# A change to a kernel

A Trainium2 kernel in raw Bass. Each change is traced through the code before it is run; then its result is given, and at the end why.

## The inputs

From the reference program:

~~~python
D_MODEL = 1024
BATCH = 1
SEQ = 512
DEPTH = 2
HEAD_DIM = 64
ROPE_THETA = 10000.0
EPS = 1e-6
N_MIXERS = 2
DIL_GROUPS = ((128, 1), (512, 4), (2048, 16))
N_DIL_GROUPS = len(DIL_GROUPS)
DIL_HEADS = D_MODEL // HEAD_DIM
DIL_WIDTH = DIL_HEADS * HEAD_DIM
DIL_IN = 3 * N_DIL_GROUPS * DIL_WIDTH + DIL_WIDTH
DIFF_HEADS = D_MODEL // HEAD_DIM // 2
DIFF_QK_DIM = HEAD_DIM
DIFF_V_DIM = 2 * HEAD_DIM
DIFF_WIDTH = DIFF_HEADS * DIFF_V_DIM
DIFF_QK_WIDTH = 2 * DIFF_HEADS * DIFF_QK_DIM
DIFF_IN = 2 * DIFF_QK_WIDTH + 2 * DIFF_WIDTH
Q_BLOCK = 128
N_DIL_LAYERS = (DEPTH + 1) // 2
N_DIFF_LAYERS = DEPTH // 2
MEM_LEN = 256
MIX_WIDTH = D_MODEL
ML_HEADS = 4
ML_WIDTH = MIX_WIDTH // 2
ML_HD = ML_WIDTH // ML_HEADS
ML_CHUNK = 64
RG_WIDTH = MIX_WIDTH - ML_WIDTH
RG_BLOCKS = 4
RG_BW = RG_WIDTH // RG_BLOCKS
RG_CONV = 4
RG_C = 8.0
IN_COLS = 4 * ML_WIDTH + 2 * ML_HEADS + 2 * RG_WIDTH
SW_HEADS = 16
SW_KV_HEADS = 4
SW_HD = D_MODEL // SW_HEADS
SW_WINDOW = 128
X_HEADS = 4
def setup_inputs(seed=0):
    out = dict(first_inputs(seed))
    for name, value in second_inputs(seed + 1).items():
        if name != "x":
            out[name + "_2"] = value
    return out
def setup_inputs(seed=0):
    import zlib
    import numpy as np
    out = dict(_drawn_inputs(seed))
    spreads = {}
    factors = {'diff_lambda_q2': 3.062,
     'diff_lambda_k2': 8.0,
     'ev_conv_b_2': 3.679,
     'ev_rg_ba_2': 8.0,
     'ev_rg_bx_2': 8.0,
     'od_sinks_2': 3.437,
     'g_mix_post_2': 4.487,
     'g_x_pre_2': 4.908,
     'g_x_post_2': 4.224,
     'g_mem_2': 3.17,
     'g_ff_pre_2': 4.633,
     'g_ff_post_2': 4.893}
    for name, (base, spread) in spreads.items():
        noise = np.random.default_rng([zlib.crc32(name.encode()), seed]).standard_normal(out[name].shape)
        drawn = base * np.exp(spread * noise) if base else spread * noise
        out[name] = __import__('jax').numpy.asarray(drawn.astype(out[name].dtype))
    for name, factor in factors.items():
        out[name] = (out[name] * factor).astype(out[name].dtype)
    return out
~~~

## The kernel

This version passes the check below. Parts that the changes do not touch are left out, as marked.

~~~python
import math
from contextlib import ExitStack
import numpy as np
import concourse.bass as bass
from concourse import mybir
F32 = mybir.dt.float32
F32R = mybir.dt.float32r
BF16 = mybir.dt.bfloat16
I32 = mybir.dt.int32
ALU = mybir.AluOpType
ACT = mybir.ActivationFunctionType
AX = mybir.AxisListType.X
S = 512
D = 1024
P = 128
KT = D // P
# ... lines 17 to 42 left out
PHASE_TILES = [("dil", 80), ("dil_out", 8), ("diff", 32), ("diff_out", 8), ("ev", 25), ("ev_out", 8),
               ("x0", 24), ("x0_out", 8), ("ff0", 64), ("sw", 12), ("sw_out", 8),
               ("x1", 24), ("x1_out", 8), ("ff1", 64)]
FF_FORMS = 64 + 3 * STRASSEN
BASE, FIRST_LOAD = {}, {}
_at, _load = 0, 0
for _n, _c in PHASE_TILES:
    BASE[_n], FIRST_LOAD[_n] = _at, _load
    _at += FF_FORMS if _n in ("ff0", "ff1") else _c
# ... lines 52 to 62 left out
GAINS_POST = {"dil": 0, "diff": 1, "ev": 2, "sw": 3, "x0": 4, "x1": 5, "ff0": 6, "ff1": 7}
def build(nc, x, mem, positions, tiles, cols, post, consts, masks, maskd_in, rgw, out, upto="all"):
    ctx = ExitStack()
    with ctx:
# ... lines 67 to 73 left out
        F = sb("F", [P, KT, S])
        uh = sb("uh", [P, KT, S], F32R)
        ul = sb("ul", [P, KT, S], F32R)
# ... lines 77 to 137 left out
        uh_ready = sem("uh_ready")
        u_ready = sem("u_ready")
# ... lines 140 to 170 left out
        class Count:
            def __init__(self):
                self.n = {}
            def get(self, key):
                return self.n.get(key, 0)
            def add(self, key, k=1):
                self.n[key] = self.n.get(key, 0) + k
                return self.n[key]
# ... lines 179 to 191 left out
        def load_of(n):
            return n - 3 * STRASSEN * ((n >= BASE["ff0"] + FF_FORMS) + (n >= BASE["ff1"] + FF_FORMS))
# ... lines 194 to 197 left out
        for n in range(BASE["x0"]):
            comes_to(n, n % 2)
        for l, first in ((0, BASE["x0"]), (1, BASE["sw"])):
# ... lines 201 to 232 left out
        UNIT = {"dil": 0, "diff": 32, "ev": 64, "x0": 80, "sw": 96, "x1": 128}
        AUX = {"dil": 0, "diff": 72, "ev": 96, "sw": 100}
        READY = {"dil": 0, "diff": 24, "ev": 32, "sw": 36}
        LIN = {"dil": 0, "diff": 80, "ev": 112, "x0": 137, "sw": 153, "x1": 165}
# ... lines 237 to 281 left out
        xv = wk(6144, 2048).rearrange("p (t n) -> p t n", t=2)
        def xq_hi(m): return work_parts[:, 8192 + 512 * m:8704 + 512 * m]
        def xq_lo(m): return work_parts[:, 512 * m:512 * m + 512]
        def xsm(k): return wk(14336 + 256 * (k % 3), 256)
        def xpt(k): return wk(12288 + 256 * (k % 2), 256)
        def sraw(a): return wk(512 * (a % 2))
        def svt(a): return wk(12288 + 512 * (a - 2))
        def skp(a): return wk(1024 + 1024 * a)
        def skm(a): return wk(1536 + 1024 * a)
        def sk(l, m): return (skp if l % 2 == m else skm)(l // 2)[64 * m:64 * m + 64, :]
        def sq_(t): return wk(3072 + 512 * t)
        sv = wk(7168, 1024).rearrange("p (t n) -> p t n", t=TT)
        def ssm(k): return wk(8192 + 512 * (k % 3)).rearrange("p (c n) -> p c n", c=2)
        def spt(k): return wk(13312 + 512 * (k % 2))
        stmp = wk(10240)
        scos, ssin, sang, srr = eA
        srot = wk(11264)
        YF = wk(8192, 4096).rearrange("p (t n) -> p t n", t=TT)
        def hidden(f): return F[:, 4 * (f % 2):4 * (f % 2) + 4, :]
        hid_hi7, hid_lo7 = F_parts[:, 0:4, :], F_parts[:, 4:8, :]
        def hs(a): return wk(7168 + 512 * (a % 2))
        def rows_hi(i): return forms[:, 2 * i, :].rearrange("p (k n) -> p k n", k=2)
        def rows_lo(i): return forms[:, 2 * i + 1, :].rearrange("p (k n) -> p k n", k=2)
        def rows_sum(i): return wk(1024 * i + 512).rearrange("p (k n) -> p k n", k=2)
        def half_sum(a): return wk(12288 + 1024 * a, 1024).rearrange("p (t n) -> p t n", t=2)
        def quarter_sum(t, nb): return YF[:, 2 * t:2 * t + 2, 512 * nb:512 * nb + 512]
        yms, yrms, yinv = stat[:, 28:32], stat[:, 8:12], stat[:, 12:16]
        rms, inv = stat[:, 16:20], stat[:, 20:24]
        ynms, nms = stat[:, 60:64], stat[:, 4:8]
        yhms = stat[:, 40:44]
        hroot, hnms = stat[:, 12:16], stat[:, 16:20]
        ycor, cor = stat[:, 24:28], stat[:, 56:60]
        def negmax(u): return stat[:, 32 + 2 * (u % 2):34 + 2 * (u % 2)]
        def den(u): return stat[:, 36 + 2 * (u % 2):38 + 2 * (u % 2)]
        rden = stat[:, 40:42]
        def frden(p): return stat[:, 20 + 4 * p:24 + 4 * p]
        def rdn(u): return stat[:, 56 + 2 * (u % 2):58 + 2 * (u % 2)]
        def fden(p): return stat[:, 48 + 4 * p:52 + 4 * p]
        lqk = stat[:, 44:46]
        nsink = stat[:, 108:124]
        dspare, spare = stat[:, 124:125], stat[:, 125:126]
        c8, nc8 = stat[:, 80:84], stat[:, 84:88]
        hba, hbx = stat[:, 88:92], stat[:, 92:96]
        tmp16 = stat[:, 96:104]
        subcol, lam2, neglam = stat[:, 104:105], stat[:, 105:107], stat[:, 107:108]
        def col(name, k=0, n=1):
            return colv[:, COLS[name] + k:COLS[name] + k + n]
        junk = wk(15360, 1024)
        ones4 = esm(0)
        emax, extra = stat[:, 0:16], stat[:, 16:32]
        def sinkx(u): return stat[:, 44 + 2 * (u % 2):46 + 2 * (u % 2)]
# ... lines 333 to 338 stand in the diff
            return (MOVED_MEM if mem else MOVED) if begun else PLAIN
        def mem_banks(banks):
            return banks[4:] + banks[:4]
        def half_ps(half, k, banks=PLAIN):
            return PS[:, banks[4 * half + 2 * (k // 4) + k % 2], k % 4 // 2 * 256:k % 4 // 2 * 256 + 256]
        def early(heads):
            first = [(0, t, k) for k in range(heads) for t in range(3)] + [(0, 3, k) for k in range(heads)]
            return first + [(0, t, k) for k in range(heads, 7) for t in range(TT)]
        SW_EARLY = [(0, t, k) for k in range(6) for t in (2, 0, 1)] + [(0, 3, k) for k in range(6)]
        SW_EARLY += [(0, t, 6) for t in range(TT)] + [(1, 2, 0), (1, 2, 1)] + [(0, t, 7) for t in range(TT)]
        EV_EARLY = [(0, t, k) for k in range(7) for t in range(TT)] + [(1, 2, k) for k in range(6)]
        EV_EARLY += [(0, t, 7) for t in range(TT)]
        DIL_EARLY = early(7) + [(1, 0, 0), (1, 0, 1)] + [(0, t, 7) for t in range(TT)]
        DIFF_EARLY = [(0, t, k) for k in range(2) for t in range(2)] + [(0, 2, 0), (0, 2, 1)] + early(6)[6:15]
        DIFF_EARLY += [(0, 3, k) for k in range(4)] + [(0, t, 5) for t in range(3)] + [(0, 3, 4), (0, 3, 5)]
        DIFF_EARLY += [(1, 0, k) for k in range(4)] + [(0, t, 6) for t in range(TT)]
        DIFF_EARLY += [(1, 0, 4), (1, 0, 5)] + [(0, t, 7) for t in range(TT)]
        DIL_BANKS = ((SB0, SB1), (OB, XB))
        def fo_bank(p): return (OB, TB1)[p]
        def o_bank(k): return (OB, XB)[k % 2]
        def sw_bank(k): return SB0 if k >= 24 else (SB0, 0)[k % 2]
        xn = wk(8192, 4096).rearrange("p (t n) -> p t n", t=TT)
        Y0 = {"x0": 20, "sw": 36, "x1": 44}
        FF_Y0 = [0, 57]
        REGION = (2, 6, 4, 2, 4, 6, 4)
        REGION_FREE = (-3, -1, 0, 1, 3, 2, 5)
        block = ctx.enter_context(nc.Block())
        @block.sync
        def _(sp):
            def load(n, s, again=True, at=None):
                at = n if at is None else at
                src = tiles[at] if isinstance(at, int) else tiles[bass.ds(at, 1)].rearrange("a p n -> (a p) n")
                for h in range(2):
                    hc = slice(512 * h, 512 * h + 512)
                    if again:
                        sp.wait_ge(lo_ready, n * 2 + (h - 3))
                    sp.dma_start(raw[:, s, hc], src[:, hc]).then_inc(loaded[s][h], 16)
            def load_ahead(n):
                s, _ = raw_loads[n]
                at = n - BASE["x0"]
                for h in range(2):
                    hc = slice(512 * h, 512 * h + 512)
                    if at in (2, 3):
                        sp.wait_ge(exp_ready, UNIT["ev"] + 16)
                    else:
                        sp.wait_ge(lo_ready, 2 * (n - (2 if at < 2 else 4)) + h + 1)
                    sp.dma_start(raws[s][:, hc], tiles[load_of(n)][:, hc]).then_inc(loaded[s][h], 16)
            def ff_loads(l):
                b, at = BASE[f"ff{l}"], FIRST_LOAD[f"ff{l}"]
                for q, g in enumerate(FF_GROUPS):
                    for j in range(4):
# ... lines 390 to 437 left out
                    for s in range(2):
                        load(i * 2 + (first + s), (load_of(first) + s) % 2, at=i * 2 + (first - back + s))
                if (end - first) % 2:
                    load(end - 1, load_of(end - 1) % 2, at=load_of(end - 1))
            loads(BASE["diff_out"] + 5, BASE["x0"])
            for n in range(BASE["x0"], BASE["ff0"]):
                load_ahead(n)
            ff_loads(0)
            b = BASE["sw"]
            for m in range(5):
                load_ahead(b + m)
            for m in range(12):
                if m >= 6:
                    swap_halves(sraw(m), m, LIN["sw"] + m + 1)
                load_ahead(b + m + 5)
                if m >= 6:
                    continue
                if m in (2, 3):
                    sp.wait_ge(aux_taken, AUX["sw"] + m - 1)
                    for at in (0, 64):
                        sp.dma_start(skm(m - 2)[64 - at:128 - at, :], skp(m - 2)[at:at + 64, :])\
                            .then_inc(keys_mirrored[m - 2], 16)
                else:
                    swap_halves(sraw(m), m, LIN["sw"] + m + 1)
            for n in range(b + 17, BASE["ff1"]):
                load_ahead(n)
            ff_loads(1)
            sp.wait_ge(out_done, 16 * TT)
        @block.gpsimd
        def _(pool):
            def rest(n, slot, src, weights=None):
                for h in range(2):
                    hc = slice(512 * h, 512 * h + 512)
                    pool.wait_ge(hi_ready, n * 2 + (h + 1))
                    if weights is not None and h == 0:
                        pool.wait_ge(probs_ready, weights)
                    nc.gpsimd.tensor_tensor(w_of(wl, slot)[:, hc], src[:, hc], w_of(wh, slot)[:, hc].bitcast(F32),
                                            ALU.subtract).then_inc(lo_ready, 1)
            with pool.Fori(0, N_D // D_TILES) as i:
                for j in range(D_TILES):
                    rest(i * D_TILES + j, j % D_RING, raws[j % 2])
            def rests(first, end):
                turns = (end - first) // G_RING
                if turns:
                    with pool.Fori(0, turns) as i:
                        for j in range(G_RING):
                            rest(i * G_RING + (first + j), slot_of(first + j), raw_of_tile(first + j))
                for n in range(first + turns * G_RING, end):
                    rest(n, slot_of(n), raw_of_tile(n))
            def ff_rests(l):
                for n in range(BASE[f"ff{l}"], BASE[f"ff{l}"] + FF_FORMS):
# ... lines 489 to 501 stand in the diff
            c = Count()
            def three(out, hi_w, lo_w, hi_x, lo_x, start, stop, w_is_lhs=True, goes_on=False):
                for m, (w, v) in enumerate(((hi_w, hi_x), (hi_w, lo_x), (lo_w, hi_x))):
                    a, b = (w, v) if w_is_lhs else (v, w)
                    last = nc.tensor.matmul(out, a, b, start=start and m == 0, stop=stop and m == 2,
                                            skip_group_check=goes_on)
                return last
            def feature_tile(n, slot, bank, lin, width=S, first_u=None, taken=lin_evac, leaves=False, at=0):
                wait(pe, taken, lin - 1)
                for k in range(KT):
                    if k % 4 == 0:
                        pe.wait_ge(lo_ready, n * 2 + (k // 4 + 1))
                    if first_u is not None:
                        pe.wait_ge(u_ready, first_u + max(k, 2) + 1)
                    ks = slice(k * P, (k + 1) * P)
                    last = three(PS[:, bank, 0:width], w_of(wh, slot)[:, ks], w_of(wl, slot)[:, ks],
                                 uh[:, k, at:at + width], ul[:, k, at:at + width], k == 0, k == KT - 1)
                    if leaves and k < KT - 1:
                        last.then_inc(rows_read, 1)
                last.then_inc(tile_used, 1)
            def half_transposes(half, banks=PLAIN):
                for t in range(2):
                    pe.wait_ge(xn_ready, c.add("xn"))
                    for k in (0, 2, 1, 3, 4, 6, 5, 7):
                        last = nc.tensor.transpose(half_ps(half, k, banks)[:, t * P:(t + 1) * P],
                                                   xn[:, 2 * half + t, k * P:(k + 1) * P], ident)
                        if t == 1 and k % 4 >= 2:
                            last.then_inc(tr_ready, 1)
                return 8 * (c.add("u") - 1)
            def half_tiles(n, half, u0, banks, parts=[(m, 0, KT) for m in range(4)]):
                cs = slice(256 * half, 256 * half + 256)
                for m, k0, k1 in parts:
                    slot = slot_of(n + m)
                    for k in range(k0, k1):
                        if half == 0 and k % 4 == 0:
                            pe.wait_ge(lo_ready, (n + m) * 2 + k // 4 + 1)
                        if m == 0:
                            pe.wait_ge(u_ready, u0 + max(k, 2) + 1)
                        ks = slice(k * P, (k + 1) * P)
                        last = three(PS[:, banks[m], cs], w_of(wh, slot)[:, ks], w_of(wl, slot)[:, ks],
                                     uh[:, k, cs], ul[:, k, cs], k == 0, k == KT - 1)
                    if half:
                        last.then_inc(tile_used, 1)
            def first_tiles(n, u0, taken=y_copied, evacuated=None, banks=PLAIN):
                half_tiles(n, 0, u0, banks, [(0, 0, KT), (1, 0, KT), (2, 0, KT), (3, 0, 4)])
                pe.wait_ge(taken, c.get("out") if evacuated is None else evacuated)
                u1 = half_transposes(1, banks)
                half_tiles(n, 0, u0, banks, [(3, 4, KT)])
                half_tiles(n, 1, u1, banks)
            def scores(U, parts, ahead=1):
                wait(pe, max_ready, U + 1 - ahead)
# ... lines 553 to 565 left out
            def tok_block(n, slot0, K, banks, u0=None, free=None, rows=None, t0=0):
                xh, xl = rows or (uh, ul)
                for j in range(K // 2):
                    slot = (slot0 + j) % G_RING
                    for t, b in enumerate(banks):
                        if free is not None and j == 0:
                            wait(pe, y_evac, free(t))
                        for kk in range(2):
# ... lines 574 to 576 left out
                            if u0 is not None and t == 0:
                                pe.wait_ge(u_ready, u0 + k + 1)
# ... lines 579 to 604 left out
            def begin(n, u0, pieces, banks=MOVED):
                for nb, t, k in pieces:
                    at = n + 4 * nb
                    slot, ts, ws = slot_of(at + k // 2), slice(t * P, (t + 1) * P), slice(k % 2 * 512, k % 2 * 512 + 512)
                    if nb or t in (0, 2):
                        pe.wait_ge(lo_ready, 2 * at + k + 1)
                        pe.wait_ge(u_ready, u0 + k + 1)
                    ins = three(PS[:, banks[4 * nb + t], :], w_of(wh, slot)[:, ws], w_of(wl, slot)[:, ws], uh[:, k, ts],
                                ul[:, k, ts], k == 0, k == KT - 1, w_is_lhs=False)
# ... lines 614 to 617 left out
            def out_projection(name, begun=0, mem=False, free=None):
# ... lines 619 to 626 left out
                def piece(t, j):
                    slot, ts = slot_of(n + j), slice(t * P, (t + 1) * P)
                    for kk in range(2):
                        k, ws = 2 * j + kk, slice(kk * 512, kk * 512 + 512)
                        last = three(PS[:, banks[4 + t], :], w_of(wh, slot)[:, ws], w_of(wl, slot)[:, ws], uh[:, k, ts],
                                     ul[:, k, ts], k == 0, k == KT - 1, w_is_lhs=False)
                    return last
                def turn_rows():
                    pe.wait_ge(y_copied, c.get("out") - 4)
# ... lines 636 to 860 left out
            def attend(name, units, between=None, tiles=None):
# ... lines 862 to 868 left out
                def unit_scores(n):
# ... lines 870 to 875 left out
                    if units[n].get("keys") is not None:
                        pe.wait_ge(units[n]["keys"], 32)
                    scores(U + n, units[n]["scores"], ahead=1 if n == 0 else units[n].get("ahead", 2))
# ... lines 879 to 981 left out
            def cross(l, u0):
# ... lines 983 to 990 left out
                pe.wait_ge(y_copied, c.get("out"))
# ... lines 992 to 1087 left out
            if on("ff0"):
                u_sw = mlp(0, cross(0, u_mem))
            if on("sw"):
# ... lines 1091 to 1100 left out
                def quarter(n):
# ... lines 1102 to 1107 left out
                    for k in (2 * q, 2 * q + 1):
                        ks = slice(k * P, (k + 1) * P)
                        last = three(PS[:, XB, :], w_of(wh, slot)[:, ks], w_of(wl, slot)[:, ks],
                                     uh[:, k, :], ul[:, k, :], k == 0, k == KT - 1)
# ... lines 1112 to 1145 left out
            if on("ff1"):
                mlp(1, cross(1, out_projection("sw_out", 2, True)))
        @block.scalar
        def _(act):
# ... lines 1150 to 1187 left out
            def norm_hi(gain, nt):
                for k in range(KT):
                    act.wait_ge(tr_ready, c.add("tr"))
                    nc.scalar.activation(uh[:, k, 0:nt * P], PS[:, k, 0:nt * P], ACT.Identity,
                                         scale=col(gain[0], gain[1] + k)).then_inc(uh_ready, 1)
                c.add("u", KT)
            def half_hi(gain, half, banks=PLAIN):
                for k in range(KT):
                    if k % 4 < 2:
                        act.wait_ge(tr_ready, c.add("tr"))
                    else:
                        act.wait_ge(u_ready, c.get("u") + k - 1)
                    nc.scalar.activation(uh[:, k, 256 * half:256 * half + 256], half_ps(half, k, banks), ACT.Identity,
                                         scale=col(gain[0], gain[1] + k)).then_inc(uh_ready, 1)
                c.add("u", KT)
            def split_input(k0, k1):
                for k in range(k0, k1):
                    nc.scalar.activation(uh[:, k, :], F[:, k, :], ACT.Copy).then_inc(uh_ready, 1)
            def split_read_rows(k0, k1):
                for k in range(k0, k1):
                    act.wait_ge(rows_read, c.get("rows") + k + 1)
                    nc.scalar.activation(uh[:, k, :], F[:, k, :], ACT.Copy).then_inc(uh_ready, 1)
# ... lines 1210 to 1475 left out
            if on("ev"):
                b = BASE["ev"]
                def ev_tile(m):
# ... lines 1479 to 1484 left out
                    elif m < 9:
                        take(b + m, F[:, m - 1, :], m % 2)
# ... lines 1487 to 1494 left out
                    else:
                        act.wait_ge(tile_used, b + m + 1)
                        nc.scalar.activation(F[:, m // 4 - 3, :], PS[:, m % 2, :], ACT.Tanh, scale=0.5)\
# ... lines 1498 to 1509 left out
                def head_hi(p0, p1):
                    for p in range(p0, p1):
                        act.wait_ge(rows_read, c.get("rows") + min(p + 1, KT - 1))
                        nc.scalar.activation(uh[:, p, :], F[:, EV_HEADS[p], :], ACT.Copy).then_inc(uh_ready, 1)
# ... lines 1514 to 1543 left out
                        nc.scalar.drain().then_inc(act_step, 1)
                    if m == 8:
                        act.wait_ge(pe_step, c.add("pe"))
                        nc.scalar.activation(emax, PS[:, 4, 0:16], ACT.Copy, scale=-1.0)
                        nc.scalar.activation(extra, PS[:, 4, 16:32], ACT.Exp, scale=-1.0)
                        nc.scalar.drain().then_inc(act_step, 1)
                    if m in RG_AFTER:
                        rg_start(RG_AFTER.index(m))
                    if m - 1 in RG_AFTER:
                        rg_root(RG_AFTER.index(m - 1))
                    if m == 10:
                        act.wait_ge(dve_step, 4)
                    if m >= 10:
                        ml_exps(m - 10)
                    if m >= 12:
                        ml_pt(m - 12)
                b = BASE["ev_out"]
                ml_exps(15)
                head_hi(3, 4)
                split_g(b + 3)
                head_hi(4, 6)
                ml_pt(13)
                act.wait_ge(y_taken, 16 + 3)
                head_hi(6, 7)
                ml_pt(14)
                split_g(b + 4)
                ml_pt(15)
                split_g(b + 5)
                split_g(b + 6)
                act.wait_ge(y_taken, 16 + 4)
                head_hi(7, 8)
                c.add("rows", KT - 1)
                ask_gain("ev")
            if on("ev_out"):
                out_projection("ev_out", ("g_mem", 0), 0, begun=6)
            def cross(l):
                name = f"x{l}"
                b = BASE[name]
                for m in range(8):
                    split_g(b + m + 3)
                    take(b + m, xk_hi(m), KEYS[m], width=MEM)
                c.add("bank", 2)
                act.wait_ge(h_tile, c.add("h", TT))
                for t in range(TT):
                    norm_squares(H, [t], waits=False)
                    split_g(b + 11 + t)
                half_hi(("g_x_pre", 8 * l), 0, CROSS)
                for m in range(15, 20):
                    split_g(b + m)
                half_hi(("g_x_pre", 8 * l), 1, CROSS)
                def ex(k):
                    exps(UNIT[name] + k, [(xsm(k), negmax(k)[:, 0:1], den(k)[:, 0:1])])
# ... lines 1596 to 1601 stand in the diff
                        nc.scalar.activation(ssin, ssin, ACT.Sin)
                        nc.scalar.activation(scos, scos, ACT.Sin)
                        nc.scalar.drain().then_inc(act_step, 1)
# ... lines 1605 to 1611 stand in the diff
                        row = 2 * (k // 4 - 1) + k % 2
                        act.wait_ge(y_taken, Y0[name] + 4 * (row // 2) + 4)
                        split_input(row, row + 1)
                ask_gain(name)
                act.wait_ge(y_taken, Y0[name] + 16)
                if on(name + "_out"):
                    out_projection(name + "_out", ("g_ff_pre", 8 * l), rows=6)
            def mlp(l):
                b, f0, h0 = BASE[f"ff{l}"], 32 * l, (7 * STRASSEN + 4) * l
                ask_gain(f"ff{l}")
                def rows(f, i, src, added=None):
                    if f:
                        act.wait_ge(tile_used, b + FF_AT[f"d{f - 1}"] + i + 1)
                    if added is None:
                        act.wait_ge(hid_sq, f0 + 4 * f + 4)
                    else:
                        act.wait_ge(rows_added, 4 * (STRASSEN * l + f) + added)
                    nc.scalar.activation(rows_hi(i), src, ACT.Copy).then_inc(hid_hi, 1)
                def hid(f, j):
                    act.wait_ge(tile_used, b + FF_AT[f"u{f}"] + j + 1)
                    nc.scalar.activation(hs(j), PS[:, j if f == 0 else j % 2, :], ACT.Relu).then_inc(ff_taken, 1)
                    if f > 1 and j == 0:
                        act.wait_ge(hid_ready, h0 + 7 * f - 7)
                    nc.scalar.drain()
                    nc.scalar.activation(hidden(f)[:, j, :], hs(j), ACT.Square).then_inc(hid_sq, 1)
                hid(0, 0)
                for j in range(3):
                    split_g(b + 4 + j)
                    hid(0, j + 1)
                for f in range(STRASSEN):
                    h, d = hidden(f), b + FF_AT[f"d{f}"]
                    split_g(d - 1)
                    rows(f, 0, h[:, 0:2, 0:256])
                    rows(f, 1, rows_sum(1), 1)
                    rows(f, 2, rows_sum(2), 3)
                    rows(f, 3, h[:, 2:4, 0:256])
                    rows(f, 4, rows_sum(4), 2)
                    rows(f, 5, rows_sum(5), 4)
                    rows(f, 6, h[:, 2:4, 256:512])
                    for i in range(10):
                        if i < 4:
                            hid(f + 1, i)
                        split_g(d + i)
                        if f == STRASSEN - 1 and i == 5:
                            act.wait_ge(hid_ready, h0 + 7 * STRASSEN)
                            act.wait_ge(hid_sq, f0 + 32)
                            for k in range(4):
                                nc.scalar.activation(hid_hi7[:, k, :], hidden(7)[:, k, :], ACT.Copy)\
                                    .then_inc(hid_hi, 1)
                split_g(b + FF_FORMS - 1)
                c.add("bank", 3)
                def square(t):
# ... lines 1664 to 1673 left out
            if on("x0"):
                cross(0)
            if on("ff0"):
                mlp(0)
            if on("sw"):
# ... lines 1679 to 1685 left out
                def ex(k):
                    w = P if k % 4 == 0 else 2 * P
                    act.wait_ge(max_ready, UNIT["sw"] + k + 1)
                    for m in range(2):
                        nc.scalar.activation(ssm(k)[:, m, 0:w], ssm(k)[:, m, 0:w], ACT.Exp, scale=-1.0,
                                             bias=negmax(k)[:, m:m + 1], accum_out=den(k)[:, m:m + 1])
                        nc.scalar.activation(sinkx(k)[:, m:m + 1], negmax(k)[:, m:m + 1], ACT.Exp,
                                             bias=col("sinks", 2 * (k // 4) + m))
                    nc.scalar.drain().then_inc(exp_ready, 1)
                def split_heads(k):
                    heads = {20: (0, 1), 21: (1, 3), 22: (3, 4), 23: (4, 5), 26: (5, 6), 30: (6, 7)}.get(k)
# ... lines 1697 to 1699 left out
                    for h in range(*heads):
                        act.wait_ge(rows_read, c.get("rows") + h + 1)
                        nc.scalar.activation(uh[:, h, :], F[:, h, :], ACT.Copy).then_inc(uh_ready, 1)
                ex(0)
                for k in range(32):
                    if k < 31:
                        ex(k + 1)
# ... lines 1707 to 1723 left out
            if on("ff1"):
                mlp(1)
        @block.vector
        def _(dve):
# ... lines 1728 to 1761 left out
            def norm_lo(gain, nt=TT):
                for k in range(KT):
                    dve.wait_ge(uh_ready, c.add("uh"))
                    v.scalar_tensor_tensor(ul[:, k, 0:nt * P], PS[:, k, 0:nt * P], col(gain[0], gain[1] + k),
                                           uh[:, k, 0:nt * P].bitcast(F32), ALU.mult, ALU.subtract)\
                        .then_inc(u_ready, 1)
            def half_lo(gain, half, banks=PLAIN):
                for k in range(KT):
                    dve.wait_ge(uh_ready, c.add("uh"))
                    cs = slice(256 * half, 256 * half + 256)
                    v.scalar_tensor_tensor(ul[:, k, cs], half_ps(half, k, banks), col(gain[0], gain[1] + k),
                                           uh[:, k, cs].bitcast(F32), ALU.mult, ALU.subtract).then_inc(u_ready, 1)
            def last_tokens(scaled, gain, mem_of=None, again=False, banks=PLAIN):
                at = c.get("rms")
# ... lines 1776 to 1798 left out
            def last_blocks(added, times_gain, gain):
                at = c.get("rms")
# ... lines 1801 to 1819 left out
            def split_lo(k0, k1):
                for k in range(k0, k1):
                    dve.wait_ge(uh_ready, c.add("uh"))
                    v.tensor_tensor(ul[:, k, :], F[:, k, :], uh[:, k, :].bitcast(F32), ALU.subtract)\
                        .then_inc(u_ready, 1)
# ... lines 1825 to 1832 left out
            def out_projection(gain, mem_of=None, again=False, begun=False, rows=2):
                banks = out_banks(begun, mem_of is not None)
                if not begun:
                    split_lo(rows, KT)
# ... lines 1837 to 1865 left out
            def sw_turned(dst):
                v.tensor_tensor(dst, stmp, dst, ALU.subtract)
# ... lines 1868 to 1872 left out
            def turn(dst, src, a, n_lin, n_swap, tmp, by_residue=False, between=None):
# ... lines 1874 to 1884 left out
                v.tensor_tensor(dst, tmp, dst, ALU.subtract)
# ... lines 1886 to 1903 left out
            def setup():
                dve.wait_ge(act_step, 1)
                v.tensor_tensor(tmp16[:, 0:4], tmp16[:, 0:4], tmp16[:, 4:8], ALU.add)
                v.tensor_tensor(neglam, lam2[:, 1:2], lam2[:, 0:1], ALU.subtract)
# ... lines 1908 to 1924 left out
            def dil_result(A, ap):
                dve.wait_ge(pv_done, A * 4 + 4)
                dst = F[:, A, :] if isinstance(A, int) else \
                    F[:, bass.ds(A, 1), :].rearrange("p a n -> p (a n)")
# ... lines 1929 to 1959 left out
            def dil_last(A, par):
# ... lines 1961 to 1963 left out
                split_lo(2, 3)
                dil_max(A, 1)
                dil_weights(A, 0)
                split_lo(3, 4)
                dil_weights(A, 1)
                dil_max(A, 2)
                split_lo(4, 6)
                dil_max(A, 3)
                dil_weights(A, 2)
                split_lo(6, 7)
# ... lines 1974 to 1981 left out
            split_lo(0, 2)
# ... lines 1983 to 1985 left out
            split_lo(7, KT)
# ... lines 1987 to 2009 left out
            def diff_result(A, p):
                dve.wait_ge(head_tr, A + 1)
                dst = F[:, A, :] if isinstance(A, int) else \
                    F[:, bass.ds(A, 1), :].rearrange("p a n -> p (a n)")
# ... lines 2014 to 2061 left out
            def last_max(L, A):
                if isinstance(L, int) and L == 7:
                    split_lo(0, 1)
                diff_max(A, 3)
                if isinstance(L, int) and L == 7:
                    split_lo(1, 2)
            def diff_last():
# ... lines 2069 to 2072 left out
                split_lo(2, 3)
                diff_weights(7, 1, 0)
                diff_max(7, 1)
                split_lo(3, 4)
                diff_weights(7, 1, 1)
                diff_max(7, 2)
                def weights_2_max_3():
                    split_lo(4, 5)
                    diff_weights(7, 1, 2)
                    diff_max(7, 3)
                    split_lo(5, 6)
# ... lines 2084 to 2088 left out
                split_lo(6, 7)
# ... lines 2090 to 2092 left out
                split_lo(7, KT)
# ... lines 2094 to 2104 left out
            if on("ev"):
# ... lines 2106 to 2120 left out
                def gelu(q):
                    dve.wait_ge(lin_evac, L0 + 6 + q)
                    v.tensor_tensor(gel, F[:, 4 + q, :], F[:, 4 + q, :], ALU.mult)
# ... lines 2124 to 2126 left out
                    v.tensor_tensor(gel, gel, F[:, 4 + q, :], ALU.mult)
                    v.drain().then_inc(gelu_arg, 1)
                def rg_gates(q):
# ... lines 2130 to 2139 left out
                    v.scalar_tensor_tensor(F[:, 4 + q, :], rh, 1.0, F[:, 4 + q, :], ALU.add, ALU.mult)
                def rg_scan(q):
# ... lines 2142 to 2146 left out
                    v.scalar_tensor_tensor(F[:, 4 + q, :], F[:, 4 + q, :], 0.5, rh, ALU.mult, ALU.mult)
                    v.drain().then_inc(rg_dve, 1)
                def ml_rows():
# ... lines 2150 to 2157 left out
                    v.tensor_tensor(gtmp[0][64:68, :], gif[64:68, :], gtmp[0][64:68, :], ALU.subtract)
# ... lines 2159 to 2163 left out
                    v.tensor_tensor(gtmp[1][0:4, :], gif[0:4, :], gtmp[0][0:4, :], ALU.subtract)
# ... lines 2165 to 2196 left out
                def ml_result(h):
                    dve.wait_ge(pv_done, UNIT["ev"] + 4 * h + 4)
                    v.scalar_tensor_tensor(F[:, h, :], F[:, h, :], 1.0, PS[:, 6, :], ALU.add, ALU.mult)
                    v.drain().then_inc(y_taken, 1)
                def head_lo(p0, p1):
                    for p in range(p0, p1):
                        dve.wait_ge(uh_ready, c.add("uh"))
                        v.tensor_tensor(ul[:, p, :], F[:, EV_HEADS[p], :], uh[:, p, :].bitcast(F32), ALU.subtract)\
                            .then_inc(u_ready, 1)
# ... lines 2206 to 2255 left out
            def angles():
                v.tensor_copy(sang, pos[:, :])
                step()
                v.tensor_scalar(sang, sang, freq, None, ALU.mult)
                for dst, turn, quarter in ((ssin, 0.0, 0.0), (scos, 0.25, math.pi / 2)):
                    step()
                    v.tensor_scalar(srr, sang, 1.0 / (2 * math.pi), turn, ALU.mult, ALU.add)
                    step()
                    v.tensor_scalar(srr, srr, 12582912.0, -12582912.0, ALU.add, ALU.add)
                    step()
                    v.scalar_tensor_tensor(dst, srr, -6.28125, sang, ALU.mult, ALU.add)
                    step()
                    v.scalar_tensor_tensor(dst, srr, -(2 * math.pi - 6.28125), dst, ALU.mult, ALU.add)
                    step()
                    v.tensor_scalar(dst, dst, quarter, math.pi, ALU.add, ALU.min)
                    step()
                    v.tensor_scalar(dst, dst, -math.pi, None, ALU.max)
                v.drain().then_inc(dve_step, 1)
            def cross(l):
                name = f"x{l}"
                b = BASE[name]
                def low_part(dst, hi, bank, tiles):
                    dve.wait_ge(lin_evac, LIN[name] + tiles)
                    v.tensor_tensor(dst, PS[:, bank, 0:dst.shape[-1]], hi.bitcast(F32), ALU.subtract)\
                        .then_inc(cross_lo, 1)
                def query_lo(m):
                    low_part(xq_lo(m), xq_hi(m), QUERY[m] if m < 4 else m % 2, 8 + m + 1)
                for m in range(8):
                    low_part(xk_lo(m), xk_hi(m), KEYS[m], m + 1)
                norm_rows(H, range(2))
                for nb in range(2):
                    for t in range(2):
                        if t == 0:
                            dve.wait_ge(bank_done, c.add("bank"))
                        else:
                            dve.wait_ge(tile_used, b + 8 + 4 * nb + 4)
                        v.tensor_copy(xv[:, t, nb * 512:nb * 512 + 512], PS[:, 2 + 2 * nb + t, :])\
                            .then_inc(y_copied, 1)
                    if nb == 0:
                        half_lo(("g_x_pre", 8 * l), 0, CROSS)
                        norm_rows(H, range(2, TT))
                half_lo(("g_x_pre", 8 * l), 1, CROSS)
                if l == 0:
                    angles()
                def mx(k):
                    mask_max(UNIT[name] + k, [(xsm(k), PS[:, SB0 + k % 2, 0:MEM], maskn[:, 0:MEM], 1.0 / 16,
                                               negmax(k)[:, 0:1], BIG)], buffers=3)
                def result(k):
                    h, n = k // TT, k % TT
                    dve.wait_ge(pv_done, UNIT[name] + k + 1)
                    v.tensor_copy(F[:, 2 * h:2 * h + 2, n * P:(n + 1) * P],
                                  PS[:, o_bank(k), 0:256].rearrange("p (d n) -> p d n", d=2)).then_inc(y_taken, 1)
# ... lines 2308 to 2328 stand in the diff
                out_projection(("g_ff_pre", 8 * l), rows=6)
            def mlp(l):
                b = BASE[f"ff{l}"]
                f0, k0, hi0 = 32 * l, c.get("bank"), (7 * STRASSEN + 4) * l
                def add_rows(f):
                    h = hidden(f)
                    a11, a12, a21, a22 = h[:, 0:2, 0:256], h[:, 2:4, 0:256], h[:, 0:2, 256:512], h[:, 2:4, 256:512]
                    dve.wait_ge(hid_sq, f0 + 4 * f + 4)
                    v.tensor_tensor(rows_sum(1), a21, a22, ALU.add).then_inc(rows_added, 1)
                    v.tensor_tensor(rows_sum(4), a11, a21, ALU.subtract).then_inc(rows_added, 1)
                    step()
                    v.tensor_tensor(rows_sum(2), rows_sum(1), a11, ALU.subtract).then_inc(rows_added, 1)
                    step()
                    v.tensor_tensor(rows_sum(5), a12, rows_sum(2), ALU.subtract).then_inc(rows_added, 1)
                    step()
                def low_rows(f, i):
                    h = hidden(f)
                    src = {0: h[:, 0:2, 0:256], 3: h[:, 2:4, 0:256], 6: h[:, 2:4, 256:512]}.get(i)
                    dve.wait_ge(hid_hi, hi0 + 7 * f + i + 1)
                    v.tensor_tensor(rows_lo(i), rows_sum(i) if src is None else src, rows_hi(i).bitcast(F32),
                                    ALU.subtract).then_inc(hid_ready, 1)
                def raw_of(f, j):
                    s, n = place_loads(l, f"d{f}", j)
                    for h in range(2):
                        dve.wait_ge(loaded[s][h], 16 * n)
                    return raws[s]
                def add_tiles(f, q):
                    d = b + FF_AT[f"d{f}"]
                    if q == 0:
                        if f:
                            dve.wait_ge(lo_ready, 2 * (b + FF_AT[f"d{f - 1}"] + 6) + 2)
                        ins = v.tensor_tensor(sum_1, raw_of(f, 1), raw_of(f, 0), ALU.subtract)
                    elif q == 1:
                        ins = v.tensor_tensor(sum_2, raw_of(f, 2), sum_1, ALU.subtract)
                    elif q == 2:
                        ins = v.tensor_tensor(raws[PLACES[1]], raw_of(f, 2), raws[PLACES[1]], ALU.subtract)
                    else:
                        dve.wait_ge(lo_ready, 2 * (d + 1) + 2)
                        ins = v.tensor_tensor(sum_1, raw_of(f, 3), sum_2, ALU.subtract)
                    ins.then_inc(tiles_added, 1)
                    step()
                sums = [half_sum(0), half_sum(1), half_sum(2), quarter_sum(0, 0), quarter_sum(1, 1),
                        quarter_sum(0, 1), quarter_sum(1, 0)]
                def take(f, i):
                    dve.wait_ge(tile_used, b + FF_AT[f"d{f}"] + i + 1)
                    region = PS[:, REGION[i]:REGION[i] + 2, :]
                    into = {0: (6, 4, 5), 1: (4,), 2: (5,)}.get(i, (i,)) if f >= DIRECT else (i,)
                    for m in into[:-1]:
                        v.tensor_tensor(sums[m], sums[m], region, ALU.add)
                    i = into[-1]
                    if f == 0:
                        v.tensor_copy(sums[i], region).then_inc(y_evac, 1)
# ... lines 2381 to 2387 left out
                for f in range(STRASSEN):
# ... lines 2389 to 2401 left out
                    for i in range(6):
# ... lines 2403 to 2407 left out
                        if f == STRASSEN - 1 and i >= 2:
                            k = i - 2
                            dve.wait_ge(hid_hi, hi0 + 7 * STRASSEN + k + 1)
                            v.tensor_tensor(hid_lo7[:, k, :], hidden(7)[:, k, :], hid_hi7[:, k, :].bitcast(F32),
                                            ALU.subtract).then_inc(hid_ready, 1)
# ... lines 2413 to 2429 left out
                else:
                    at = c.get("rms")
# ... lines 2432 to 2436 left out
            if on("x0"):
                cross(0)
            if on("ff0"):
                mlp(0)
            if on("sw"):
# ... lines 2442 to 2450 left out
                def mx(k):
                    w = P if k % 4 == 0 else 2 * P
                    s0 = 2 * (k // 4)
                    mask_max(UNIT["sw"] + k, [(ssm(k)[:, m, 0:w], PS[:, sw_bank(k) + m, 0:w], maskn[:, 768 - w:768],
                                               0.125, negmax(k)[:, m:m + 1], nsink[:, s0 + m:s0 + m + 1])
                                              for m in range(2)], buffers=3)
                def result(t):
                    dve.wait_ge(pv_done, UNIT["sw"] + 4 * t + 4)
                    v.tensor_copy(F[:, t, :], PS[:, OB, :]).then_inc(y_taken, 1)
                sw_cos(5)
                mx(0)
                for k in range(32):
                    if k < 31:
                        mx(k + 1)
# ... lines 2465 to 2483 left out
                    heads = {21: (0, 1), 22: (1, 2), 23: (2, 3), 26: (3, 4), 27: (4, 5), 28: (5, 6), 30: (6, 7)}.get(k)
                    if heads is not None:
                        split_lo(*heads)
                result(7)
                v.drain()
                split_lo(7, KT)
# ... lines 2490 to 2493 left out
            if on("ff1"):
                mlp(1)
def tile_list():
# ... lines 2497 to 2499 left out
    def tok(w, row, at):
        out.append(("t", w, row, at))
# ... lines 2502 to 2637 left out
~~~

## The check

Each version is built for the chip and then run in the instruction-level simulator with its race detector on. The run must end, and the outputs must be finite and agree with the reference within bounds. A version can fail by a data race, a semaphore race, a deadlock, NaN or inf, wrong values, a read of memory that it has not written, or a refusal by the build. The simulator fills memory that was never written with NaN and refuses most reads of bytes that still belong to an earlier tile.

## Change 1, to the kernel above

~~~diff
--- before.py
+++ after.py
@@ -333,6 +333,7 @@
         BIG = 3e38
         PLAIN, MOVED, MOVED_MEM = [0, 1, 2, 3, 4, 5, 6, 7], [0, 1, 7, 2, 3, 4, 5, 6], [0, 1, 7, 2, 5, 6, 3, 4]
         CROSS, QUERY = [0, 1, 6, 7, 0, 1, 6, 7], [2, 3, 4, 5]
+        CROSS_U = (96, 168)
         KEYS = [0, 1, 7, 2, 0, 1, 7, 0]
         FORTH, MEM_FORTH = (0, 1, 2, 3), (2, 3, 0, 1)
         def out_banks(begun, mem):
@@ -489,13 +490,22 @@
                     rest(n, slot_of(n), form_source(n)[0])
             in_units = BASE["sw"] + 9
             rests(N_D, BASE["x0"])
-            rests(BASE["x0"], BASE["ff0"])
+            def heads_lo(l, u):
+                for k in range(4):
+                    pool.wait_ge(uh_ready, u + k + 1)
+                    nc.gpsimd.tensor_tensor(ul[:, k, :], F[:, k, :], uh[:, k, :].bitcast(F32), ALU.subtract)\
+                        .then_inc(u_ready, 1)
+            rests(BASE["x0"], BASE["x0_out"] + 3)
+            heads_lo(0, CROSS_U[0])
+            rests(BASE["x0_out"] + 3, BASE["ff0"])
             ff_rests(0)
             rests(BASE["sw"], in_units)
             for t in range(7):
                 n = in_units + t
                 rest(n, slot_of(n), raw_of_tile(n), weights=UNIT["sw"] + 4 * t + 4)
-            rests(in_units + 7, BASE["ff1"])
+            rests(in_units + 7, BASE["x1_out"] + 3)
+            heads_lo(1, CROSS_U[1])
+            rests(BASE["x1_out"] + 3, BASE["ff1"])
             ff_rests(1)
         @block.tensor
         def _(pe):
@@ -1596,6 +1606,8 @@
                 for m in range(8):
                     if m:
                         split_g(b + 16 + m + 3)
+                    if m == 7:
+                        ex(1)
                     take(b + 16 + m, xq_hi(m), QUERY[m] if m < 4 else m % 2)
                     if l == 0 and m == 5:
                         act.wait_ge(dve_step, 5)
@@ -1605,7 +1617,7 @@
                     if m == 6:
                         ex(0)
                 for k in range(16):
-                    if k < 15:
+                    if 0 < k < 15:
                         ex(k + 1)
                     pt(UNIT[name] + k, xpt(k), PS[:, TB0 + k % 2, 0:MEM])
                     if k in (6, 7, 10, 11, 14, 15):
@@ -2308,21 +2320,23 @@
                 for m in range(6):
                     query_lo(m)
                 mx(0)
+                mx(1)
                 for k in range(16):
-                    if k < 15:
+                    if 1 < k < 15:
                         mx(k + 1)
                     dve.wait_ge(exp_ready, UNIT[name] + k + 1)
                     v.reciprocal(rdn(k)[:, 0:1], den(k)[:, 0:1])
                     step()
                     v.tensor_scalar(xsm(k), xsm(k), rdn(k)[:, 0:1], None, ALU.mult).then_inc(probs_ready, 1)
+                    if k == 1:
+                        mx(2)
                     if k >= 2:
                         result(k - 2)
                     if k in (2, 4):
                         query_lo(6 + k // 4)
-                    if k in (8, 9, 12, 13):
-                        row = 2 * (k // 4 - 2) + k % 2
-                        split_lo(row, row + 1)
                 result(14)
+                c.add("uh", 4)
+                dve.wait_ge(u_ready, CROSS_U[l] + 4)
                 split_lo(4, 5)
                 result(15)
                 split_lo(5, 6)
~~~

### Trace

1. The hunks, in order.
 - Constants: `CROSS_U = (96, 168)`, used as a base count on `uh_ready` and `u_ready`.
 - Pool: `heads_lo` writes `ul[:, 0..3, :]` from `F` and `uh`. It is placed after the rest of tile `x0_out+2` (and `x1_out+2`).
 - Activation: `ex(1)` moves ahead of `take(b + 23, ...)`, and the loop skips `ex` at k = 0.
 - Vector: `mx(1)` is issued before the loop, and `mx(2)` moves behind the normalisation of unit 1. Rows 0..3 of `split_lo` are removed, `c.add("uh", 4)` is added, and a wait `u_ready >= CROSS_U[l] + 4` is added.

2. Is the spacing of the two constants right? `half_hi` gives 8 `uh_ready` increments per half, and a phase of head rows gives 8. From the head rows of x0 to those of x1 there are 8 for the x0 heads, 16 for the ff0 norm, 16 for the sw norm, 8 for the sw heads, 8 for the memory norm, and 16 for the x1 norm. The sum is 72, and 168 - 96 = 72. The two constants agree with each other.

3. Is 96 right as the first base? Backwards from x0 there are 16 for its own norm, 8 for memory, 8 for ev heads, 16 for the ev norm, 8 for diff heads, 16 for the diff norm, and 8 for dil heads, which makes 80. The first norm must then contribute 16, as two halves. Its call stands in left-out lines. With two `half_hi` calls the base is 96; with one `norm_hi` it would be 88. The printed lines do not decide it, and this stays the residual risk. The mutual agreement in step 2 speaks for a value that was counted.

4. Which rows does Pool need? Activation at k = 6, 7, 10, 11, 14, 15 computes `row = 2 * (k // 4 - 1) + k % 2`, giving 0, 1, 2, 3, 4, 5. For x0, row 0 waits `y_taken` 24, row 2 waits 28 and row 4 waits 32. Each split increments `uh_ready` once, so rows 0..3 bring 97..100. Pool waits 97, 98, 99, 100 for k = 0..3, one count for each row it reads.

5. Can Pool read `F` too early? Row 0 belongs to head 0, written by `result(0..3)`. Vector's `y_taken` increments lead to Activation's wait, then to `split_input`, then to `uh_ready`, then to Pool. Later results write rows 4..7, disjoint from what Pool reads. For k = 3, head 1 needs units 4..7 and `y_taken` 28, which the same wait covers.

6. Can Pool overwrite `ul` while TensorE still reads it for the query tiles? The last query tile is m = 7. `take(b + 23)` precedes the loop on Activation, and row 0 is split only at k = 6. Since the take follows `tile_used` of that tile, the chain orders the read before Pool's write. The value and key tiles come earlier in TensorE's order.

7. Is there a semaphore race on `u_ready`, now raised by two engines? Vector's increments up to 96, the last of them in `half_lo`, come before its `result` calls, so they come before Pool's 97. Vector then waits for 100 before `split_lo(4, 5)`, so its next increment is the 101st. `c.add("uh", 4)` puts that call's wait at `uh_ready` 101, which is row 4. A wait for any value meets one fixed increment.

8. Does Pool's block form a cycle? It has finished tiles through `x0_out+2`. Activation's last `split_g` before the loop is `b + 16 + 7 + 3` = b + 26 = `x0_out+2`, since x0 has 24 tiles. No `split_g` is printed in the k loop, and `x0_out+3` is split in the projection, after `y_taken` for all 16 units. TensorE reads those tiles only in the unbegun projection. Loads ahead wait on `lo_ready` of n - 4, so they run as far as `x0_out+6` and then pause. Nothing that the units need is behind Pool's wait. The split of `rests` gives 27 and 5 tiles for layer 0, and 31 and 5 for layer 1. `rest` uses absolute tile numbers in each.

9. Is the Pool operand legal? `tensor_tensor` takes two SBUF tensors and writes SBUF, the same dtypes as `rest`. No PSUM is touched. All three operands share partitions, so each Q7 core reads its own 16. The low part is an elementwise subtraction, so the values match the removed Vector ones.

10. Activation's `ex(1)`: it waits `max_ready` for `mx(1)`, which needs scores 1. Could scores 1 need `take(7)`? In the passing order Vector ran `mx(1)` before the weights of unit 0, so TensorE issues scores 1 before the transposes of unit 0. Scores go to `SB0 + 1`, while query 7 goes to bank 1. Query low parts 0..5 precede `mx(0)`, and query 6 comes only at k = 2, so scores 1 cannot need the later low parts. A wait on the last `lin_evac` before scores 1 would make a cycle; TensorE's cross lines are left out, and no printed use calls for one.

11. Does `ex(1)` overlap other bytes? `xsm(1)` is work columns 14592..14848, and `xq_hi(7)` is 11776..12288. `den(1)` is stat 38..40 and `negmax(1)` is 34..36. `take(7)` touches none of them.

12. The `mx` order: new Vector order is 0, 1, weights 0, weights 1, 2, then k = 2 gives 3, k = 3 gives 4, and k = 14 gives 15. All sixteen are present once. Activation gives ex 0, 1, then k = 1 gives 2, and k = 14 gives 15. `mx(2)` reuses `negmax(0)`, and Vector has already waited for exp of units 0 and 1. `ex(2)` overwrites `den(0)` after `mx(2)`, which follows the reciprocal of `den(0)`.

13. Is there a cycle around `mx(2)`? Vector at k = 1 waits for `ex(1)`, which needs only `mx(1)`. Activation then does take 7 and `pt(0)`, which needs weights 0, already given. `ex(2)` waits `mx(2)`, which needs scores 2, and those need `max_ready` of unit 0. It closes forward. `mx(3)` and its three-slot reuse are where they were.

14. Later readers: the projection reads `ul` rows 0..3 after `u_ready` 97..100, raised by Pool's own completions. The next writers of `F` follow the projection and Vector's wait for 100.

15. Weighing: the riskiest new access is Pool's write of `ul[:, k, :]`, closed by `pool.wait_ge(uh_ready, u + k + 1)` if the base 96 holds. The remaining doubts are that base and the hidden TensorE order around query tile 7; either would show as a hang or a race. The forecast is a pass.

Verdict before the run: it passes the check (chance of passing: 79 in 100).

### Result

The version passed the check. It also gave the right result on a Trainium2 chip.

## Why change 1 passed

A near version failed with a data race:

~~~text
RaceCondition: Single-core race (core 0)
WRITE(ul) without proper synchronization with prior op READ(ul) which is PE instruction #6435, but this WRITE is only synchronized with PE instructions through #6427.
Prior Instruction I-9457 :  PE Matmult out=[dt.float32@PS_set+512:[[4096, 128], [1, 512]]] in=[dt.float32r@ul_set:[[4096, 128], [1, 512]], dt.float32r@wh_set:[[4096, 128], [1, 128]]] start_tensor_calc=False stop_tensor_calc=False tile_size=(128, 128) tile_position=(0, 0) 
[cut]
~~~

From that version to this one:

~~~diff
--- before.py
+++ after.py
@@ -334,5 +334,5 @@
         PLAIN, MOVED, MOVED_MEM = [0, 1, 2, 3, 4, 5, 6, 7], [0, 1, 7, 2, 3, 4, 5, 6], [0, 1, 7, 2, 5, 6, 3, 4]
         CROSS, QUERY = [0, 1, 6, 7, 0, 1, 6, 7], [2, 3, 4, 5]
-        CROSS_U = (0, 0)
+        CROSS_U = (96, 168)
         KEYS = [0, 1, 7, 2, 0, 1, 7, 0]
         FORTH, MEM_FORTH = (0, 1, 2, 3), (2, 3, 0, 1)
@@ -2336,5 +2336,6 @@
                         query_lo(6 + k // 4)
                 result(14)
-                print('CROSS_U', l, c.get("uh")); c.add("uh", 4)
+                c.add("uh", 4)
+                dve.wait_ge(u_ready, CROSS_U[l] + 4)
                 split_lo(4, 5)
                 result(15)
~~~

The change could most easily break where Pool starts writing `ul[:, k, :]`. Vector's old `split_lo` of a row came after the results of its head's four units, in Vector's own order, while Pool has only `pool.wait_ge(uh_ready, u + k + 1)`. With `CROSS_U = (96, 168)` the layer 0 waits are 97..100, and `split_input` raises these counts only in the unit loop. That is after Activation's `take(b + 16 + m, ...)` for m = 7 and after the `y_taken` waits, so the last query tile has been read and the `F` rows are written.

The near version had `CROSS_U = (0, 0)`. Its waits of 1..4 were met long before. Pool was then held only by the rest of `x0_out+2` (or `x1_out+2`), whose high part is split before the take of query 7. The message names a PE read of `ul` at offset 0, 512 wide, into bank 1. This is likely query tile 7 at k = 0, because `m % 2` gives bank 1; the layer is not named. The rule, from the message, is that a write must be synchronised with prior reads.

The near version also lacked `dve.wait_ge(u_ready, CROSS_U[l] + 4)`. In this version it puts Pool's four increments before Vector's next one, so `u_ready` counts keep their rows. Leaving out that wait alone was not run.

The trace in hindsight. The forecast was right. Steps 3, 4, 6 and 7 decided it: the base, one wait per row, the order after the last query tile, and the handover of `u_ready`. One false detail is in step 5, "Later results write rows 4..7": results 4..7 write rows 2 and 3, possibly while Pool reads row 0. The waits for 99 and 100 still protect rows 2 and 3. Recounted, 80 + 16 = 96, and 8 + 16 + 16 + 8 + 8 + 16 = 72. The clean run supports the base of 96 left open in step 3, and settles that the order feared in step 10 does not hang. Steps 3, 6 and 10 leaned on left-out lines: the first norm's call, the body of `take`, and TensorE's cross lines.

To carry over. When row splits move to another engine under absolute semaphore counts, recount the base and check that each wait lies beyond the last read of the overwritten operand. Check too that the old engine waits for the moved increments before adding its own.
